# SBUF placement of the large transposed float32r operands: new start offsets modulo 512 bytes across the shared, GLA, FFN and differential-attention regions

A Trainium2 kernel in raw Bass, reviewed for correctness before it was run.

## The reference

~~~python
import math
import jax, jax.numpy as jnp
from jax import lax
import numpy as np
D_MODEL = 2048
BATCH = 1
SEQ = 256
DEPTH = 2
N_A_LAYERS = DEPTH // 2
N_B_LAYERS = DEPTH - N_A_LAYERS
EPS = 1e-6
GLA_HEADS = 4
GLA_DK = D_MODEL // 2
GLA_DV = D_MODEL
GLA_HK = GLA_DK // GLA_HEADS
GLA_HV = GLA_DV // GLA_HEADS
GLA_GATE_RANK = 16
GLA_GATE_TAU = 16.0
GLA_CHUNK = 64
GLA_IN = 2 * GLA_DK + 2 * GLA_DV + GLA_GATE_RANK
DIFF_HEAD_DIM = 128
DIFF_HEADS = D_MODEL // (2 * DIFF_HEAD_DIM)
DIFF_VDIM = 2 * DIFF_HEAD_DIM
DIFF_QK = DIFF_HEADS * 2 * DIFF_HEAD_DIM
DIFF_V = DIFF_HEADS * DIFF_VDIM
Q_BLOCK = 128
D_FF = -(-8 * D_MODEL // (3 * 256)) * 256
kernel_name = "yoco_gla_diffattn_hybrid"
def rms_norm(x, gain):
    xf = x.astype(jnp.float32)
    y = xf * lax.rsqrt(jnp.mean(xf * xf, axis=-1, keepdims=True) + EPS)
    return (y * gain.astype(jnp.float32)).astype(x.dtype)
def alibi_slopes(n_heads):
    return 2.0 ** (-8.0 * jnp.arange(1, n_heads + 1, dtype=jnp.float32) / n_heads)
def swiglu(h, w_in, w_out):
    g, u = jnp.split(h @ w_in, 2, axis=-1)
    return (jax.nn.silu(g) * u) @ w_out
def gla_mixer(h, w_in, w_alpha2, b_alpha, head_gain, w_out):
    B, S, _ = h.shape
    C = GLA_CHUNK
    N = S // C
    proj = h @ w_in
    q, k, v, r, a_low = jnp.split(
        proj, [GLA_DK, 2 * GLA_DK, 2 * GLA_DK + GLA_DV, 2 * GLA_DK + 2 * GLA_DV], axis=-1)
    log_a = jax.nn.log_sigmoid((a_low @ w_alpha2 + b_alpha).astype(jnp.float32)) / GLA_GATE_TAU
    def heads(t, d):
        return t.astype(jnp.float32).reshape(B, N, C, GLA_HEADS, d).transpose(0, 3, 1, 2, 4)
    qc = heads(q, GLA_HK) * (GLA_HK ** -0.5)
    kc = heads(k, GLA_HK)
    vc = heads(v, GLA_HV)
    bcum = jnp.cumsum(heads(log_a, GLA_HK), axis=3)
    b_last = bcum[:, :, :, -1:, :]
    q_dec = qc * jnp.exp(bcum)
    k_inv = kc * jnp.exp(-bcum)
    k_end = kc * jnp.exp(b_last - bcum)
    causal = jnp.tril(jnp.ones((C, C), dtype=bool))
    attn = jnp.where(causal, jnp.einsum('bhntk,bhnsk->bhnts', q_dec, k_inv), 0.0)
    o_intra = jnp.einsum('bhnts,bhnsv->bhntv', attn, vc)
    def step(state, inp):
        q_n, k_n, v_n, dec_n = inp
        o_n = jnp.einsum('bhtk,bhkv->bhtv', q_n, state)
        state = state * dec_n[..., None] + jnp.einsum('bhsk,bhsv->bhkv', k_n, v_n)
        return state, o_n
    s0 = jnp.zeros((B, GLA_HEADS, GLA_HK, GLA_HV), jnp.float32)
    xs = (jnp.moveaxis(q_dec, 2, 0), jnp.moveaxis(k_end, 2, 0), jnp.moveaxis(vc, 2, 0),
          jnp.moveaxis(jnp.exp(b_last[:, :, :, 0, :]), 2, 0))
    _, o_inter = lax.scan(step, s0, xs)
    o = o_intra + jnp.moveaxis(o_inter, 0, 2)
    o = rms_norm(o, head_gain)
    o = o.transpose(0, 2, 3, 1, 4).reshape(B, S, GLA_DV)
    o = o * jax.nn.silu(r.astype(jnp.float32))
    return o.astype(h.dtype) @ w_out
def shared_kv(z, kv_norm, w_kv, k_gain):
    B, S, _ = z.shape
    kv = rms_norm(z, kv_norm) @ w_kv
    k, v = jnp.split(kv, [DIFF_QK], axis=-1)
    k = rms_norm(k.reshape(B, S, DIFF_HEADS, 2, DIFF_HEAD_DIM), k_gain)
    k = k.transpose(0, 2, 3, 1, 4)
    v = v.reshape(B, S, DIFF_HEADS, DIFF_VDIM).transpose(0, 2, 1, 3)
    return k, v
def diff_attention(h, k, v, w_q, q_gain, lq1, lk1, lq2, lk2, head_gain, w_out, lambda_init):
    B, S, _ = h.shape
    q = rms_norm((h @ w_q).reshape(B, S, DIFF_HEADS, 2, DIFF_HEAD_DIM), q_gain)
    q = q.astype(jnp.float32).transpose(0, 2, 3, 1, 4) * (DIFF_HEAD_DIM ** -0.5)
    lam = (jnp.exp(jnp.sum(lq1.astype(jnp.float32) * lk1.astype(jnp.float32)))
           - jnp.exp(jnp.sum(lq2.astype(jnp.float32) * lk2.astype(jnp.float32)))
           + lambda_init)
    slopes = alibi_slopes(DIFF_HEADS)
    nb = S // Q_BLOCK
    qb = q.reshape(B, DIFF_HEADS, 2, nb, Q_BLOCK, DIFF_HEAD_DIM).transpose(3, 0, 1, 2, 4, 5)
    kf = k.astype(jnp.float32)
    vf = v.astype(jnp.float32)
    key_pos = jnp.arange(S)
    def block(args):
        q_blk, i = args
        q_pos = i * Q_BLOCK + jnp.arange(Q_BLOCK)
        dist = (q_pos[:, None] - key_pos[None, :]).astype(jnp.float32)
        bias = -slopes[:, None, None] * dist
        s = jnp.einsum('bhcqd,bhcsd->bhcqs', q_blk, kf) + bias[None, :, None]
        s = jnp.where(dist >= 0, s, -jnp.inf)
        p = jax.nn.softmax(s, axis=-1)
        a = p[:, :, 0] - lam * p[:, :, 1]
        return jnp.einsum('bhqs,bhsv->bhqv', a, vf)
    o = lax.map(block, (qb, jnp.arange(nb)))
    o = o.transpose(1, 2, 0, 3, 4).reshape(B, DIFF_HEADS, S, DIFF_VDIM)
    o = rms_norm(o, head_gain) * (1.0 - lambda_init)
    o = o.transpose(0, 2, 1, 3).reshape(B, S, DIFF_V).astype(h.dtype)
    return o @ w_out
def setup_inputs(seed: int = 0) -> dict:
    key = jax.random.key(seed)
    ks = jax.random.split(key, 24)
    f32 = jnp.float32
    def w(k, shape, fan_in):
        return jax.random.normal(k, shape, f32) * (fan_in ** -0.5)
    def gain(k, shape):
        return 1.0 + 0.02 * jax.random.normal(k, shape, f32)
    return {
        "x": jax.random.normal(ks[0], (BATCH, SEQ, D_MODEL), f32),
        "gla_attn_norm": gain(ks[1], (N_A_LAYERS, D_MODEL)),
        "gla_w_in": w(ks[2], (N_A_LAYERS, D_MODEL, GLA_IN), D_MODEL),
        "gla_w_alpha2": w(ks[3], (N_A_LAYERS, GLA_GATE_RANK, GLA_DK), GLA_GATE_RANK),
        "gla_b_alpha": 0.1 * jax.random.normal(ks[4], (N_A_LAYERS, GLA_DK), f32),
        "gla_head_norm": gain(ks[5], (N_A_LAYERS, GLA_HV)),
        "gla_w_out": w(ks[6], (N_A_LAYERS, GLA_DV, D_MODEL), GLA_DV),
        "kv_norm": gain(ks[7], (D_MODEL,)),
        "w_kv": w(ks[8], (D_MODEL, DIFF_QK + DIFF_V), D_MODEL),
        "k_norm": gain(ks[9], (DIFF_HEAD_DIM,)),
        "diff_attn_norm": gain(ks[10], (N_B_LAYERS, D_MODEL)),
        "diff_w_q": w(ks[11], (N_B_LAYERS, D_MODEL, DIFF_QK), D_MODEL),
        "diff_q_norm": gain(ks[12], (N_B_LAYERS, DIFF_HEAD_DIM)),
        "diff_lambda_q1": 0.1 * jax.random.normal(ks[13], (N_B_LAYERS, DIFF_HEAD_DIM), f32),
        "diff_lambda_k1": 0.1 * jax.random.normal(ks[14], (N_B_LAYERS, DIFF_HEAD_DIM), f32),
        "diff_lambda_q2": 0.1 * jax.random.normal(ks[15], (N_B_LAYERS, DIFF_HEAD_DIM), f32),
        "diff_lambda_k2": 0.1 * jax.random.normal(ks[16], (N_B_LAYERS, DIFF_HEAD_DIM), f32),
        "diff_head_norm": gain(ks[17], (N_B_LAYERS, DIFF_VDIM)),
        "diff_w_out": w(ks[18], (N_B_LAYERS, DIFF_V, D_MODEL), DIFF_V),
        "ffn_norm": gain(ks[19], (DEPTH, D_MODEL)),
        "ffn_w_in": w(ks[20], (DEPTH, D_MODEL, 2 * D_FF), D_MODEL),
        "ffn_w_out": w(ks[21], (DEPTH, D_FF, D_MODEL), D_FF),
    }
def reference(x, gla_attn_norm, gla_w_in, gla_w_alpha2, gla_b_alpha, gla_head_norm, gla_w_out,
              kv_norm, w_kv, k_norm,
              diff_attn_norm, diff_w_q, diff_q_norm, diff_lambda_q1, diff_lambda_k1,
              diff_lambda_q2, diff_lambda_k2, diff_head_norm, diff_w_out,
              ffn_norm, ffn_w_in, ffn_w_out):
    k_shared = None
    v_shared = None
    for l in range(DEPTH):
        if l < N_A_LAYERS:
            i = l
            x = x + gla_mixer(rms_norm(x, gla_attn_norm[i]), gla_w_in[i], gla_w_alpha2[i],
                              gla_b_alpha[i], gla_head_norm[i], gla_w_out[i])
        else:
            if l == N_A_LAYERS:
                k_shared, v_shared = shared_kv(x, kv_norm, w_kv, k_norm)
            j = l - N_A_LAYERS
            lambda_init = 0.8 - 0.6 * math.exp(-0.3 * l)
            x = x + diff_attention(rms_norm(x, diff_attn_norm[j]), k_shared, v_shared,
                                   diff_w_q[j], diff_q_norm[j], diff_lambda_q1[j],
                                   diff_lambda_k1[j], diff_lambda_q2[j], diff_lambda_k2[j],
                                   diff_head_norm[j], diff_w_out[j], lambda_init)
        x = x + swiglu(rms_norm(x, ffn_norm[l]), ffn_w_in[l], ffn_w_out[l])
    return x
_drawn_inputs = setup_inputs
def setup_inputs(seed=0):
    import zlib
    import numpy as np
    out = dict(_drawn_inputs(seed))
    spreads = {}
    factors = {'gla_head_norm': 3.921,
     'kv_norm': 4.338,
     'k_norm': 5.731,
     'diff_attn_norm': 6.477,
     'diff_q_norm': 6.87,
     'diff_lambda_q1': 64.0,
     'diff_lambda_k1': 30.572,
     'diff_head_norm': 29.309,
     'ffn_norm': 2.838}
    for name, (base, spread) in spreads.items():
        noise = np.random.default_rng([zlib.crc32(name.encode()), seed]).standard_normal(out[name].shape)
        drawn = base * np.exp(spread * noise) if base else spread * noise
        out[name] = __import__('jax').numpy.asarray(drawn.astype(out[name].dtype))
    for name, factor in factors.items():
        out[name] = (out[name] * factor).astype(out[name].dtype)
    return out
~~~

## The kernel before

This version passed the check below.

Parts that the change does not touch are left out, as marked.

~~~python
import math
from contextlib import ExitStack
import numpy as np
import concourse.bass as bass
from concourse import mybir
F32 = mybir.dt.float32
F32R = mybir.dt.float32r
U32 = mybir.dt.uint32
ACT = mybir.ActivationFunctionType
ALU = mybir.AluOpType
AX_X = mybir.AxisListType.X
P = 128
D = 2048
S = 256
TB = S // P
CB = 512
KT = D // P
EPS = 1e-6
H_G, DK, DV, RANK, CHUNK = 4, D // 2, D, 16, 64
HK, HV = DK // H_G, DV // H_G
FT = DK // P
TAU = 16.0
HD = 128
H_D = D // (2 * HD)
LAMBDA_INIT = 0.8 - 0.6 * math.exp(-0.3 * 1)
F = -(-8 * D // (3 * 256)) * 256
PAIRS = F // CB
FKT = F // P
SQ = 32
MOVE_UNIT = 9
MOVES_BESIDE = 3
UNIT_KT = 2
SLOTS = 4
UB = KT // UNIT_KT
UBF = FKT // UNIT_KT
G_BLOCKS, O_BLOCKS, FI_BLOCKS, D_BLOCKS = 12, D // CB, 2 * PAIRS, 12
PHASES = [("gla_in", G_BLOCKS, UB), ("gla_out", O_BLOCKS, UB), ("ffn_in0", FI_BLOCKS, UB), ("ffn_out0", O_BLOCKS, UBF),
          ("diff_in", D_BLOCKS, UB), ("diff_out", O_BLOCKS, UB), ("ffn_in1", FI_BLOCKS, UB), ("ffn_out1", O_BLOCKS, UBF)]
UNIT0, BLOCK0 = {}, {}
_u = _b = 0
for _name, _blocks, _units in PHASES:
    UNIT0[_name], BLOCK0[_name] = _u, _b
    _u, _b = _u + _blocks * _units, _b + _blocks
UNITS = _u
def transpose_jobs():
    order = [("x", g, True) for g in range(4)]
    order += [("ffn0_x", 3, True)]
    pair, split = {}, {}
    for n, (name, j, is_split) in enumerate(order):
        pair[name, j] = n
        if is_split:
            split[name, j] = len(split)
    return pair, split
PAIR, SPLIT = transpose_jobs()
def turn_jobs():
    units = {}
    for n in range(4):
        units["gla_qk", n] = UNIT0["gla_in"] + UB * (n + 1) + 1
    for n in range(3):
        units["gla_o", n] = UNIT0["gla_in"] + UB * (9 + n) + 3
    units["gla_o", 3] = UNIT0["gla_out"] + 2
    for n in range(4):
        units["gla_x", n] = UNIT0["gla_out"] + block_length("gla_out", n, UB) + 1
    for n in range(3):
        units["ffn0_x", n] = UNIT0["ffn_out0"] + UBF * (n + 1) + 1
    for n in range(4):
        units["diff_k", n] = UNIT0["diff_in"] + UB * (n + 1) + 1
    for n in range(4):
        units["diff_q", n] = UNIT0["diff_in"] + UB * (n + 5) + 1
    for n, at in enumerate((UB * 10 + 1, UB * 10 + 5, UB * 11 + 5)):
        units["diff_o", n] = UNIT0["diff_in"] + at
    units["diff_o", 3] = UNIT0["diff_out"] + 2
    for n in range(4):
        units["diff_x", n] = UNIT0["diff_out"] + block_length("diff_out", n, UB) + 1
    taken = {job: unit + 8 for job, unit in units.items()}
    for name in ("gla_x", "diff_x"):
        for n in range(1, 4):
            taken[name, n] = taken[name, n - 1] + 6
    return units, taken
WOVEN = ("gla_out", "ffn_in0", "diff_out", "ffn_in1")
WEAVE = [(b, k + j) for k, length in ((0, 4), (4, 2), (6, 2)) for b in range(2) for j in range(length)]
def spot(phase, at, units):
    return WEAVE[at] if phase in WOVEN and at < len(WEAVE) else divmod(at, units)
def block_length(phase, b, units):
    return WEAVE.index((0, UB - 1)) + 1 if phase in WOVEN and b == 0 else units * (b + 1)
TURN_UNIT, TURN_TAKEN = turn_jobs()
TURN = {job: n for n, job in enumerate(TURN_UNIT)}
TURN_SPLIT = {job: n for n, job in enumerate(job for job in TURN_UNIT if job[0] not in ("gla_qk", "diff_k", "diff_q"))}
XQ_SPOT = [(2, 6), (3, 6), (0, 5), (0, 7)]
XQ_ORDER = [2, 3, 0, 1]
GAIN = {"attn": 0, "ffn0": KT, "kv": 2 * KT, "diff": 3 * KT, "ffn1": 4 * KT, "gla_head": 5 * KT}
GAIN["k"] = GAIN["gla_head"] + HV // P
GAIN["q"] = GAIN["k"] + 1
GAIN["diff_head"] = GAIN["q"] + 1
GAIN["b_alpha"] = GAIN["diff_head"] + 2 * HD // P
GAIN_ROWS = GAIN["b_alpha"] + FT
GAIN["q_scaled"] = GAIN_ROWS
GAIN["diff_head_scaled"] = GAIN_ROWS + 1
GAIN_COLS = GAIN_ROWS + 3
GATE_ROWS = 6 * RANK
A_LOW = slice(2 * RANK, 4 * RANK)
W_LOW = slice(4 * RANK, 6 * RANK)
C_IDENT, C_DIST, C_MASK, C_KEEP = 0, P, P + S, 2 * P + S
C_COLS = C_KEEP + S
E_FROM, E_INVERSE, E_END, E_ACROSS, E_SECOND = 0, S, 2 * S, 2 * S + TB * CHUNK, 3 * S + TB * CHUNK - P
def constants():
    i = np.arange(P)[:, None]
    c = np.arange(P)[None, :]
    same = (i // CHUNK) == (c // CHUNK)
    out = np.zeros((P, C_COLS), np.float32)
    out[:, C_IDENT:C_IDENT + P] = i == c
    out[:, C_MASK:C_MASK + P] = same & (i <= c)
    out[:, C_KEEP:C_KEEP + S] = np.arange(S) % CHUNK != 0
    q, k = P + i, np.arange(S)[None, :]
    out[:, C_DIST:C_DIST + S] = np.where(q >= k, (k - q).astype(np.float32), np.float32(-1e37))
    return out
def trunk(nc, x_in, attn_norm, gla_w_in, w_alpha2, b_alpha, gla_head_norm, gla_w_out, kv_norm, w_kv, k_norm,
          diff_norm, diff_w_q, q_norm, lq1, lk1, lq2, lk2, diff_head_norm, diff_w_out, ffn_norm, ffn_w_in,
          ffn_w_out, const_in, out):
    with ExitStack() as ctx:
        def sb(name, shape, dt=F32, stack=ctx):
            return stack.enter_context(nc.sbuf_tensor(name, shape, dt))
        def sem(name):
            return ctx.enter_context(nc.semaphore(name))
        def place(name, rest, stack=ctx):
            base = -(-nc.sbuf_base // 32) * 32
            gap = (rest - base) % 512
            if gap:
                sb(name, [P, gap // 4], F32, stack)
        place("gap_x", 0)
        x = sb("x", [P, TB, D])
        xT = sb("xT", [P, 2, KT, S], F32R)
        raw = sb("raw", [P, SLOTS, UNIT_KT, CB])
        w_hi = sb("w_hi", [P, SLOTS, UNIT_KT, CB], F32R)
        w_lo = sb("w_lo", [P, SLOTS, UNIT_KT, CB], F32R)
        tok = sb("tok", [P, TB, CB])
        scratch = sb("scratch", [P, TB * CB])
        junk = sb("junk", [P, CB])
        const = sb("const", [P, C_MASK])
        gain_rows = sb("gain_rows", [GAIN_ROWS, P])
        gains = sb("gains", [P, GAIN_COLS])
        neg_half = sb("neg_half", [P, 8])
        x_sq = sb("x_sq", [P, TB, 4])
        x_ss = sb("x_ss", [P, TB])
        x_ms = sb("x_ms", [P, TB])
        rstd = sb("rstd", [P, TB])
        o_sq = sb("o_sq", [P, 4])
        o_ms = sb("o_ms", [P, 4])
        o_rstd = sb("o_rstd", [P, 4])
        g_sq = sb("g_sq", [P, 8])
        g_ms = sb("g_ms", [P, 8])
        g_inv = sb("g_inv", [P, 8])
        g_rstd = sb("g_rstd", [P, 8])
        lam_e = sb("lam_e", [P, 2])
        lam_s = sb("lam_s", [P, 2])
        neg_lam = sb("neg_lam", [P, 1])
        row_max = sb("row_max", [P, 4])
        neg_max = sb("neg_max", [P, 4])
        row_sum = sb("row_sum", [P, 4])
        row_inv = sb("row_inv", [P, 4])
        with ExitStack() as s1:
            tables = sb("tables", [P, C_COLS - C_MASK], F32, s1)
            g_at = sb("g_at", [P, H_G, 3, P], F32, s1)
            g_r = sb("g_r", [P, TB, DV], F32, s1)
            lam_rows = sb("lam_rows", [P, 4, HD], F32, s1)
            with ExitStack() as s2:
                g_v = sb("g_v", [P, 2, TB, HV], F32, s2)
            v_parts = sb("v_parts", [P, 2, TB, HV], F32R, s1)
            with ExitStack() as s2:
                a_raw = sb("a_raw", [P, KT, RANK], F32, s2)
                a_w = sb("a_w", [P, KT, GATE_ROWS], F32R, s2)
                a_T = sb("a_T", [GATE_ROWS, S], F32R, s2)
                a_full = sb("a_full", [GATE_ROWS, S], F32, s2)
                gate_raw = sb("gate_raw", [GATE_ROWS, DK], F32, s2)
                w_gate = sb("w_gate", [GATE_ROWS, DK], F32R, s2)
                gate_end = nc.sbuf_base
            at_high = sb("at_high", [P, H_G, 3, P], F32R, s1)
            at_low = sb("at_low", [P, H_G, 3, P], F32R, s1)
            o_turned = sb("o_turned", [P, TB, CB], F32, s1)
            sb("gap_gate", [P, (gate_end - nc.sbuf_base) // 4], F32, s1)
            with ExitStack() as s2:
                g_q = sb("g_q", [P, FT, S], F32, s2)
                g_k = sb("g_k", [P, FT, S], F32, s2)
                log_a = sb("log_a", [P, 2, FT // 2 * S], F32, s2)
                cum = sb("cum", [P, 2, S], F32, s2)
                ends = sb("ends", [P, 2, 8], F32, s2)
                rstd_diag = sb("rstd_diag", [P, TB, P], F32, s2)
                rstd_row = sb("rstd_row", [GATE_ROWS, S], F32, s2)
                ones = sb("ones", [P, GATE_ROWS], F32, s2)
                k_next = sb("k_next", [P, FT, TB, CHUNK], F32, s2)
                k_far = sb("k_far", [P, FT, P], F32, s2)
                q_far = sb("q_far", [P, FT, P], F32, s2)
            place("gap_g", 0, s1)
            g_oT = sb("g_oT", [P, 2, KT, S], F32R, s1)
        with ExitStack() as s1:
            place("gap_h", 0, s1)
            hT = sb("hT", [P, 2, FKT, S], F32R, s1)
            x_turned = sb("x_turned", [P, 2, TB, CB], F32, s1)
        with ExitStack() as s1:
            d_q = sb("d_q", [P, 2 * H_D, S], F32, s1)
            d_k = sb("d_k", [P, 2 * H_D, S], F32, s1)
            d_at = sb("d_at", [P, H_D, 3, P], F32, s1)
            d_v = sb("d_v", [P, 2, TB, CB], F32, s1)
            probs = sb("probs", [P, 2, 3 * P], F32, s1)
            place("gap_d", 0, s1)
            with ExitStack() as s2:
                xT_q = sb("xT_q", [P, 2, KT, S], F32R, s2)
            d_oT = sb("d_oT", [P, 2, KT, S], F32R, s1)
            q_squares = sb("q_squares", [P, TB * CB], F32, s1)
            p_squares = sb("p_squares", [P, 6 * P], F32, s1)
            p_turned = sb("p_turned", [P, 6 * P], F32, s1)
        acc = [[ctx.enter_context(nc.psum_tensor(f"acc{p}{tb}", [P, CB], F32)) for tb in range(TB)] for p in range(2)]
        tps = [ctx.enter_context(nc.psum_tensor(f"tps{b}", [P, CB], F32)) for b in range(2)]
        side = [ctx.enter_context(nc.psum_tensor(f"side{b}", [P, CB], F32)) for b in range(2)]
        v_high, v_low = v_parts[:, 0, :, :], v_parts[:, 1, :, :]
        a_parts = a_w[:, :, :].rearrange("p k (n r) -> p k n r", n=3)
        ident = const[:, C_IDENT:C_IDENT + P]
        mask = tables[:, 0:P].bitcast(U32)
        dist = const[:, C_DIST:C_DIST + S]
        raw_in = [sem(f"raw_in{s}") for s in range(SLOTS)]
        hi_done = sem("hi_done")
        lo_done = sem("lo_done")
        unit_used = sem("unit_used")
        first_rows_done = sem("first_rows_done")
        evacuated = [sem(f"evacuated{p}") for p in range(2)]
        t_done = [sem(f"t_done{b}") for b in range(2)]
        t_hi = [sem(f"t_hi{b}") for b in range(2)]
        t_free = [sem(f"t_free{b}") for b in range(2)]
        x_in_sem = [sem(f"x_in{g}") for g in range(4)]
        x_first_in = sem("x_first_in")
        ident_in = sem("ident_in")
        tables_in = sem("tables_in")
        attn_gain_in = sem("attn_gain_in")
        gains_in = sem("gains_in")
        gains_t = sem("gains_t")
        gains_ready = sem("gains_ready")
        gate_in = sem("gate_in")
        small_in = sem("small_in")
        x_sq_done = sem("x_sq_done")
        x_ss_done = sem("x_ss_done")
        rstd_ready = sem("rstd_ready")
        pool_step = sem("pool_step")
        dve_step = sem("dve_step")
        act_step = sem("act_step")
        cleared = sem("cleared")
        a_hi_done = sem("a_hi_done")
        a_lo_done = sem("a_lo_done")
        a_done = sem("a_done")
        a_T_ready = sem("a_T_ready")
        gate_hi_done = sem("gate_hi_done")
        gate_lo_done = sem("gate_lo_done")
        diag_ready = sem("diag_ready")
        row_done = sem("row_done")
        row_ready = sem("row_ready")
        cum_ready = sem("cum_ready")
        z_done = sem("z_done")
        z_out = sem("z_out")
        z_ln = sem("z_ln")
        z_free = sem("z_free")
        e_exp = sem("e_exp")
        e_used = sem("e_used")
        at_done = sem("at_done")
        at_free = sem("at_free")
        o_done = sem("o_done")
        o_sq_done = sem("o_sq_done")
        o_rstd_ready = sem("o_rstd_ready")
        o_tok = sem("o_tok")
        lam_sum = sem("lam_sum")
        lam_exp = sem("lam_exp")
        g_sq_done = sem("g_sq_done")
        g_rstd_ready = sem("g_rstd_ready")
        s_done = sem("s_done")
        s_max = sem("s_max")
        s_exp = sem("s_exp")
        probs_ready = sem("probs_ready")
        out_done = sem("out_done")
        h_squares = sem("h_squares")
        h_moved = sem("h_moved")
        h_hi = sem("h_hi")
        h_lo = sem("h_lo")
        xq_hi = sem("xq_hi")
        xq_lo = sem("xq_lo")
        turn_squares = sem("turn_squares")
        turn_moved = [sem(f"turn_moved{p}") for p in range(2)]
        turn_hi = sem("turn_hi")
        p_squared = sem("p_squared")
        p_moved = sem("p_moved")
        p_out = sem("p_out")
        at_hi_done = sem("at_hi_done")
        at_lo_done = sem("at_lo_done")
        v_hi_done = sem("v_hi_done")
        turn_lo = sem("turn_lo")
        k_turned = sem("k_turned")
        def block_end(phase, b, units=UB):
            return UNIT0[phase] + block_length(phase, b, units)
        def evac_count(phase, b):
            return TB * ((BLOCK0[phase] + b) // 2 + 1)
        def leaving(buffer):
            return buffer.rearrange("q (g b k t) -> q g b k t", g=P // SQ, b=TB, t=SQ)
        def landing(buffer):
            return buffer.rearrange("q a n -> q (a n)").rearrange("q (s b k t) -> q s b k t", s=P // SQ, b=TB, t=SQ)
        squares_in = leaving(scratch[:, :])
        squares_at = landing(tok[:, :, :])
        v_in = leaving(g_v[:, 0, :, :].rearrange("q a n -> q (a n)"))
        v_at = [landing(g_v[:, n, :, :]) for n in range(2)]
        gate_at = landing(o_turned[:, :, :])
        r_in = leaving(g_r[:, 0, 0:TB * CB])
        k_at = [landing(d_v[:, n, :, :]) for n in range(2)]
        p_in = p_squares[:, :].rearrange("q (g k t) -> q g k t", g=P // SQ, t=SQ)
        p_at = p_turned[:, :].rearrange("q (s k t) -> q s k t", s=P // SQ, t=SQ)
        qs_in = leaving(q_squares[:, :])
        s_at = scratch[:, :].rearrange("q (s b k t) -> q s b k t", s=P // SQ, b=TB, t=SQ)
        q_in = leaving(d_q[:, 0:TB * CB // S, :].rearrange("q a n -> q (a n)"))
        def all_moved(engine, name, n):
            engine.wait_ge(turn_moved[TURN[name, n] % 2], 16 * MOVES * (TURN[name, n] // 2 + 1))
        x_at = [landing(x_turned[:, n, :, :]) for n in range(2)]
        def turn_buffers(name, n):
            if name == "gla_qk":
                return v_in, v_at[1]
            if name == "diff_k":
                return squares_in, k_at[n % 2]
            if name == "diff_q":
                return qs_in, k_at[n % 2]
            if name == "diff_o" and n < 2:
                return (qs_in, s_at) if n == 0 else (q_in, squares_at)
            if name == "gla_o" and n >= 2:
                return (squares_in, gate_at) if n == 2 else (r_in, squares_at)
            if name == "diff_o" and n >= 2:
                return (squares_in, k_at[0]) if n == 2 else (q_in, squares_at)
            if name == "gla_x" and n % 2:
                return r_in, v_at[1]
            if name == "ffn0_x" and n < 2:
                return squares_in, x_at[n]
            if name == "diff_x" and n % 2:
                return q_in, k_at[1]
            return squares_in, squares_at
        MOVES = (P // SQ) ** 2
        def turned(tb, at=squares_at):
            return at[:, :, tb, :, :].rearrange("q s k t -> q k s t")
        def turned_tile(k, at):
            return at[:, :, :, k, :].rearrange("q s b t -> q b s t")
        def tile_of(dst, part, kt):
            return dst[:, part, kt, :].rearrange("q (b s t) -> q b s t", b=TB, t=SQ)
        def hidden(part, n, tb):
            return hT[:, part, bass.ds(4 * n, 4), tb * P:(tb + 1) * P].rearrange("q k (s t) -> q k s t", t=SQ)
        block = ctx.enter_context(nc.Block())
        @block.sync
        def _(sp):
            def load_gain(name, vec, done):
                rows = vec.rearrange("(r p) -> r p", p=P)
                sp.dma_start(gain_rows[GAIN[name]:GAIN[name] + rows.shape[0], :], rows).then_inc(done, 16)
            tokens_in = x_in[0].rearrange("(t p) n -> p t n", p=P)
            sp.dma_start(x[:, :, 0:CB // 2], tokens_in[:, :, 0:CB // 2]).then_inc(x_first_in, 16)
            def load_tables():
                for name, vec in (("ffn0", ffn_norm[0]), ("kv", kv_norm), ("diff", diff_norm[0]), ("ffn1", ffn_norm[1]),
                                  ("gla_head", gla_head_norm[0]), ("k", k_norm), ("q", q_norm[0]),
                                  ("diff_head", diff_head_norm[0]), ("b_alpha", b_alpha[0])):
                    load_gain(name, vec, gains_in)
                sp.dma_start(const[:, C_DIST:], const_in[:, C_DIST:C_MASK]).then_inc(tables_in, 16)
                sp.dma_start(tables[:, :], const_in[:, C_MASK:]).then_inc(tables_in, 16)
            def load(slot, u, src, rounds):
                if not isinstance(u, int) or u >= SLOTS:
                    sp.wait_ge(lo_done, u + 1 - SLOTS)
                sp.dma_start(raw[:, slot, :, :], src).then_inc(raw_in[slot], 16)
            all_moves = [(g, s) for g in range(P // SQ) for s in range(P // SQ)]
            def move_squares(layer, n, at):
                moves = all_moves[MOVES_BESIDE * (at - MOVE_UNIT):][:MOVES_BESIDE] if at >= MOVE_UNIT else []
                if at == MOVE_UNIT:
                    sp.wait_ge(h_squares, TB * PAIRS * layer + TB * (n + 1))
                for g, s in moves:
                    sp.dma_start(squares_at[g * SQ:(g + 1) * SQ, s], squares_in[s * SQ:(s + 1) * SQ, g]).then_inc(h_moved, 16)
            def move_probs(n, k):
                if k == 0:
                    sp.wait_ge(p_squared, n + 1)
                    if n:
                        sp.wait_ge(p_out, 2 * n)
                for g, s in all_moves[MOVES_BESIDE * k:][:MOVES_BESIDE]:
                    sp.dma_start(p_at[g * SQ:(g + 1) * SQ, s], p_in[s * SQ:(s + 1) * SQ, g]).then_inc(p_moved, 16)
            def load_block(phase, b, w, col, units=UB):
                rows = w.rearrange("(u j p) n -> u p j n", j=UNIT_KT, p=P)
                for k in range(units):
                    u = UNIT0[phase] + b * units + k
                    if phase.startswith("ffn_out") and b == 0:
                        move_squares(int(phase[-1]), PAIRS - 1, k)
                    if phase == "diff_in" and b >= 8:
                        move_probs(b - 8, k)
                    load(u % SLOTS, u, rows[k, :, :, col:col + CB], u // SLOTS)
                    if u == 0:
                        sp.dma_start(x[:, :, CB // 2:CB], tokens_in[:, :, CB // 2:CB]).then_inc(x_in_sem[0], 16)
                    if 1 <= u < 4:
                        g = u
                        sp.dma_start(x[:, :, g * CB:(g + 1) * CB], tokens_in[:, :, g * CB:(g + 1) * CB]).then_inc(x_in_sem[g], 16)
                    if u == SLOTS - 1:
                        load_tables()
            def load_out(phase, w):
                rows = w.rearrange("(u j p) (b n) -> u p j b n", j=UNIT_KT, p=P, n=CB)
                for at in range(O_BLOCKS * UB):
                    b, k = spot(phase, at, UB)
                    u = UNIT0[phase] + at
                    load(u % SLOTS, u, rows[k, :, :, b, :], u // SLOTS)
            def load_pair(phase, w, i, layer=None):
                rows = w.rearrange("(u j p) (c n) -> u p j c n", j=UNIT_KT, p=P, n=CB)
                for at in range(2 * UB):
                    half, k = divmod(at, UB)
                    if layer is None:
                        half, k = spot(phase, at, UB)
                    else:
                        move_squares(layer, i - 1, at)
# ... lines 409 to 1434 left out
_INS = ["x", "gla_attn_norm", "gla_w_in", "gla_w_alpha2", "gla_b_alpha", "gla_head_norm", "gla_w_out", "kv_norm",
        "w_kv", "k_norm", "diff_attn_norm", "diff_w_q", "diff_q_norm", "diff_lambda_q1", "diff_lambda_k1",
        "diff_lambda_q2", "diff_lambda_k2", "diff_head_norm", "diff_w_out", "ffn_norm", "ffn_w_in", "ffn_w_out"]
def kernel(**inputs):
# ... lines 1439 to 1442 left out
    for name in _INS + ["const"]:
        a = constants() if name == "const" else np.ascontiguousarray(inputs[name])
        arrays[f"in_{name}"] = a
        args.append(nc.dram_tensor(f"in_{name}", a.shape, mybir.dt.from_np(a.dtype), kind="ExternalInput").ap())
    out = nc.dram_tensor("out_x", (1, S, D), F32, kind="ExternalOutput").ap()
# ... lines 1448 to 1451 left out
~~~

## The change

The change gives each large transposed matmul operand its own start offset within a 512-byte line: 128 for `xT`, 192 for `g_oT`, 64 for `hT`, 96 for `xT_q` and 32 for `d_oT`. `raw` is returned to offset 0, so everything after it in the shared part keeps its alignment. `xT_q` gets its own gap inside its short-lived stack, so it and `d_oT`, which share space, can have different offsets. No instruction, semaphore or shape changes.

~~~diff
--- before.py
+++ after.py
@@ -128,9 +128,11 @@
             if gap:
                 sb(name, [P, gap // 4], F32, stack)
         place("gap_x", 0)
         x = sb("x", [P, TB, D])
+        place("gap_xT", 128)
         xT = sb("xT", [P, 2, KT, S], F32R)
+        place("gap_raw", 0)
         raw = sb("raw", [P, SLOTS, UNIT_KT, CB])
         w_hi = sb("w_hi", [P, SLOTS, UNIT_KT, CB], F32R)
         w_lo = sb("w_lo", [P, SLOTS, UNIT_KT, CB], F32R)
         tok = sb("tok", [P, TB, CB])
@@ -189,23 +191,24 @@
                 ones = sb("ones", [P, GATE_ROWS], F32, s2)
                 k_next = sb("k_next", [P, FT, TB, CHUNK], F32, s2)
                 k_far = sb("k_far", [P, FT, P], F32, s2)
                 q_far = sb("q_far", [P, FT, P], F32, s2)
-            place("gap_g", 0, s1)
+            place("gap_g", 192, s1)
             g_oT = sb("g_oT", [P, 2, KT, S], F32R, s1)
         with ExitStack() as s1:
-            place("gap_h", 0, s1)
+            place("gap_h", 64, s1)
             hT = sb("hT", [P, 2, FKT, S], F32R, s1)
             x_turned = sb("x_turned", [P, 2, TB, CB], F32, s1)
         with ExitStack() as s1:
             d_q = sb("d_q", [P, 2 * H_D, S], F32, s1)
             d_k = sb("d_k", [P, 2 * H_D, S], F32, s1)
             d_at = sb("d_at", [P, H_D, 3, P], F32, s1)
             d_v = sb("d_v", [P, 2, TB, CB], F32, s1)
             probs = sb("probs", [P, 2, 3 * P], F32, s1)
-            place("gap_d", 0, s1)
             with ExitStack() as s2:
+                place("gap_q", 96, s2)
                 xT_q = sb("xT_q", [P, 2, KT, S], F32R, s2)
+            place("gap_d", 32, s1)
             d_oT = sb("d_oT", [P, 2, KT, S], F32R, s1)
             q_squares = sb("q_squares", [P, TB * CB], F32, s1)
             p_squares = sb("p_squares", [P, 6 * P], F32, s1)
             p_turned = sb("p_turned", [P, 6 * P], F32, s1)
~~~

## The check

The check is the build for the chip, then a run in the instruction-level simulator with its race detector on. The run must end, and the outputs must be finite and agree with the reference within bounds. The ways it can end:

A. it passes
B. a data race: two accesses to the same memory (SBUF, PSUM or DRAM) that nothing orders, a PSUM bank conflict among them
C. a semaphore race: a wait that different increments can meet, or an increment or clear that is not ordered with a wait and can change what the wait sees
D. deadlock or hang: instructions wait on each other for ever, whether the build finds the cycle, the simulator stops, or the run times out
E. NaN or inf turns up in an output or on the way
F. wrong values: finite, but they differ from the reference by more than the check allows
G. a read of memory that was never written or still holds another tile's data, or an access out of bounds
H. the build refuses the kernel: no space, an operand or instruction that the hardware rules do not allow, or a check of the builder such as low-precision accumulation
I. the chip stops the program with an error

## The review, before the run

Only addresses move, so the review is an address map. Sizes are bytes per partition. Tensors start on 32-byte boundaries, as `place` assumes.

**Shared part.**
- `x` takes 16384. The gap of 128, `xT` (32768) and the gap of 384 add 512 to the old layout.
- `raw` to `gain_rows` are all multiples of 512. `gains` (396, rounded to 416) and the small tensors fill exactly 1024.
- The shared part therefore ends at 112128, which is 0 modulo 512. Call this point B.

**Space.** The differential region is the largest and ends at B + 99360, or 211488 plus the start gap. The Trainium skill's SBUF page gives about 208 KiB (212992) usable, so it fits.

**GLA region.**
- After `gap_gate` the base is B + 51712. `g_oT` moves from 51712–84480 to 51904–84672.
- It still ends inside `k_next` (80832–84928), so it overlaps no new tensor.
- Its tiles no longer line up with those of `g_q`. For example, head 0's high part now reaches 192 bytes into `g_q` tile 4.
- This is harmless if all heads' scores are finished before the first `gla_o` take, about block 10. The omitted code must confirm that, but the schedule suggests it.

**FFN region.**
- `hT` is 64–90176 and `x_turned` is 90176–98368. They are adjacent and disjoint.
- `gla_x` jobs 1 and 3 use `g_r` and `g_v[:, 1]`. The `hT` tiles over the `g_v[:, 1]` landing area are written several pairs later, as before.

**Differential region.**
- `d_q`, `d_k`, `d_at`, `d_v` and `probs` total 56320, which is 0 modulo 512.
- Before, `xT_q` and `d_oT` both covered 56320–89088, and `q_squares` started at 89088, exactly where `xT_q` ended.
- Now `place("gap_q", 96, s2)` puts `xT_q` at 56416–89184.
- Leaving `s2` returns the base to 56320. `place("gap_d", 32, s1)` then puts `d_oT` at 56352–89120 and `q_squares` at 89120–93216.
- The last 64 bytes of `xT_q` (89120–89184) are now also the first 64 bytes of `q_squares`. On all partitions these are `xT_q[:, 1, 15, 240:256]`, the low part of k-tile 15 for tokens 240–255.

**Are both live together?**
- By `turn_jobs`, blocks 0–3 of `diff_in` are k and blocks 4–7 are q. `units["diff_q", n] = UNIT0["diff_in"] + UB * (n + 5) + 1` turns each q block just after it ends.
- `turn_buffers` returns `qs_in`, a view of `q_squares`, for `diff_q`.
- After block 4 the squares are written there, while blocks 5, 6 and 7 still need all of `xT_q`. Nothing rewrites the low part in between.
- Elements 0–15 of `q_squares` are g=0, b=0, k=0, so every q block overwrites them.

**Size of the error.**
- A low part is a rounding remainder, thousands of times smaller than its value. It is replaced by q entries of order 1 or more.
- Multiplied by weights of about 0.022 and summed over 128 rows, this adds at least about 0.25 to raw q values of about 6.5, for 16 tokens in three of the four q blocks.
- With the q and k gains (6.87 and 5.73), scores spread by about 39. A 4% error in q moves logits by more than 1. The head gain of 29 carries this to the output. The values stay finite.

**Race or wrong values?**
- Block 4's reads finish before its evacuation, and normalisation over `g_sq` `[P, 8]` appears to need both token halves first.
- Block 5 reads k-tile 15 in its last unit, after waiting for later weight splits. The vector engine, or an engine that waited for the squares in order to move them, probably stands before those splits in program order.
- The bad write is therefore probably ordered before the bad read, which gives a clean run with wrong numbers.
- If token half 0 is turned before half 1's matmuls end, the detector reports a race first.

Semaphore counts, PSUM banks and DMA counts are untouched. The place that deserves least trust is the pair `gap_q` 96 / `gap_d` 32.

Chances: A 4%, B 28%, C 1%, D 1%, E 2%, F 58%, G 4%, H 1%, I 1%.
Forecast: F

## The result

The version read memory that it had not written, or went out of bounds.

~~~text
RuntimeError: Attempt to read data for sbuf tensor xT_q (id: 77) accessed memory that's potentially conflicting with
  - q_squares (line 122, 
~~~

## The repair

A later version passed the same check. Against the failing version:

~~~diff
--- before.py
+++ after.py
@@ -198,22 +198,22 @@
             place("gap_h", 64, s1)
             hT = sb("hT", [P, 2, FKT, S], F32R, s1)
             x_turned = sb("x_turned", [P, 2, TB, CB], F32, s1)
         with ExitStack() as s1:
             d_q = sb("d_q", [P, 2 * H_D, S], F32, s1)
             d_k = sb("d_k", [P, 2 * H_D, S], F32, s1)
             d_at = sb("d_at", [P, H_D, 3, P], F32, s1)
             d_v = sb("d_v", [P, 2, TB, CB], F32, s1)
             probs = sb("probs", [P, 2, 3 * P], F32, s1)
+            place("gap_q", 32, s1)
             with ExitStack() as s2:
-                place("gap_q", 96, s2)
                 xT_q = sb("xT_q", [P, 2, KT, S], F32R, s2)
-            place("gap_d", 32, s1)
+            place("gap_d", 96, s1)
             d_oT = sb("d_oT", [P, 2, KT, S], F32R, s1)
             q_squares = sb("q_squares", [P, TB * CB], F32, s1)
             p_squares = sb("p_squares", [P, 6 * P], F32, s1)
             p_turned = sb("p_turned", [P, 6 * P], F32, s1)
         acc = [[ctx.enter_context(nc.psum_tensor(f"acc{p}{tb}", [P, CB], F32)) for tb in range(TB)] for p in range(2)]
         tps = [ctx.enter_context(nc.psum_tensor(f"tps{b}", [P, CB], F32)) for b in range(2)]
         side = [ctx.enter_context(nc.psum_tensor(f"side{b}", [P, CB], F32)) for b in range(2)]
         v_high, v_low = v_parts[:, 0, :, :], v_parts[:, 1, :, :]
         a_parts = a_w[:, :, :].rearrange("p k (n r) -> p k n r", n=3)
~~~

## Why

The fault is an address overlap, caused by these lines:

- `place("gap_q", 96, s2)`, inside the short stack that holds `xT_q`
- `place("gap_d", 32, s1)`, after that stack closes

**Addresses.** Count bytes per partition from the start of the differential region. `d_q`, `d_k`, `d_at`, `d_v` and `probs` take 16384 + 16384 + 12288 + 8192 + 3072 = 56320, which is 110 × 512. The shared tensors before them also end on a multiple of 512.

| Tensor | Before the change | After the change | After the repair |
|---|---|---|---|
| `xT_q` | 56320–89088 | 56416–89184 | 56352–89120 |
| `d_oT` | 56320–89088 | 56352–89120 | 56416–89184 |
| `q_squares` | from 89088 | from 89120 | from 89184 |

Closing `s2` gives back both `xT_q` and its gap, so `gap_d` starts again from 56320. With residue 32 below residue 96, `d_oT` starts and ends 64 bytes before `xT_q`. `q_squares` is placed straight after `d_oT`, so its first 64 bytes (89120–89184) are also the last 64 of `xT_q`. Those are `xT_q[:, 1, 15, 240:256]`.

**Order.** `turn_buffers` returns `qs_in`, a view of `q_squares`, for `diff_q`. `turn_jobs` gives the first of these turns unit `UB * 5 + 1` = 41 of `diff_in`. If blocks 4 to 7 are the q blocks, as the schedule suggests, block 5 covers units 40 to 47 and reaches k-tile 15 only in unit 47. Blocks 6 and 7 read that tile again. On that reading the tail of `xT_q` is still needed after `q_squares` has been written. The message names this pair: a read of `xT_q` that meets `q_squares`.

**Overlap alone is not what is refused.** `xT_q` and `d_oT` share all their bytes in the passing version before the change, and all but 64 at each end in the repaired one. The schedule puts the `diff_o` work, from unit 81, after the q blocks. What is refused is a read through a tensor whose bytes another tensor has taken.

**The repair.** Swapping the residues to 32 and 96 puts the end of `xT_q` 64 bytes below `q_squares`. Moving `gap_q` into `s1` leaves the base at 56352 after `s2` closes, and `gap_d` can only add to that. `d_oT` has the same size as `xT_q`, so `q_squares` can then never start before `xT_q` ends, whatever the residues.

Either half alone would separate the two tensors (neither run alone):

- The swap alone gives the repaired addresses.
- The move alone, with 96 and 32 kept, makes `gap_d` 448 and starts `q_squares` at 89632. That is 448 bytes higher than in the repair.

This is a cure, because the two tensors become disjoint. It is not a silenced check. The region grows by 64 bytes. `gap_xT`, `gap_raw`, `gap_g` 192 and `gap_h` 64 stay in the passing version and had no part in the fault.

**Not settled.** The message is cut short. It shows neither which instruction read nor whether further tensors were listed. Whether a semaphore orders the `q_squares` write against that read is in lines left out.

## On a chip

Probably yes, not run: the Trainium skill's SBUF page describes an operand as a start address with steps and counts, so nothing in it ties bytes to a tensor name. If the schedule holds as read above, later q blocks would multiply by squares data in place of the low parts of 16 tokens in k-tile 15, giving finite but wrong values. The size of the error rests only on the review's estimate.

## The review in hindsight

The review found the cause exactly. It worked out bytes 89120–89184, named `xT_q[:, 1, 15, 240:256]` and `q_squares`, and pointed at "the pair `gap_q` 96 / `gap_d` 32". The tool named the same two tensors, and the repair changes those two lines. The deciding step was following the base back to 56320 when `s2` closes.

It chose another letter. The step that went wrong is the last clause of "The bad write is therefore probably ordered before the bad read, which gives a clean run with wrong numbers." It assumed that an ordered read of those bytes would simply return whatever lay there. It weighed only "Race or wrong values?" and left G at 4%.

The code shows that `xT_q` and `q_squares` are two separate `nc.sbuf_tensor` allocations. A read through the first after a write through the second is a read of memory that holds another tensor's data, which is how G is worded. The review's own ordering argument therefore led to G rather than to F.

## What to carry to other kernels

When a padding gap goes inside a scoped allocation, recompute the end of the scoped tensor against everything allocated after the scope closes, because the gap is given back with it. Two tensors that share space safely at equal offsets can spill into a neighbour once their offsets differ, by up to the difference of the two. When a tensor is written over bytes of another tensor that are still to be read, expect the simulator to refuse that read, or to report a race if nothing orders the two, before any output is compared.
